# A change to a kernel

A Trainium2 kernel in raw Bass. Each change is traced through the code before it is run; then its result is given, and at the end why.

## The inputs

From the reference program:

~~~python
D_MODEL = 1024
BATCH = 1
SEQ = 256
DEPTH = 2
DEC_BATCH = 1
DEC_SEQ = 256
PAST_LEN = 128
PLE_DIM = 256
N_MIXERS = 2
N_MLA_LAYERS = (DEPTH + 1) // 2
N_GDN_LAYERS = DEPTH // 2
MLA_HEADS = 8
MLA_NOPE_DIM = 128
MLA_ROPE_DIM = 64
MLA_V_DIM = 128
MLA_Q_LORA = 256
MLA_KV_LORA = 128
MLA_IN_DIM = MLA_Q_LORA + MLA_KV_LORA + MLA_ROPE_DIM
ROPE_THETA = 10000.0
Q_BLOCK = 128
GDN_HEADS = 8
GDN_DK = 128
GDN_DV = 128
GDN_CONV = 5
GDN_CHUNK = 64
GDN_QKV_DIM = 2 * GDN_HEADS * GDN_DK + GDN_HEADS * GDN_DV
GDN_IN_DIM = GDN_QKV_DIM + GDN_HEADS * GDN_DV + 4 * GDN_HEADS
N_EXPERTS = 16
D_EXPERT = 1024
EC_CAPACITY_FACTOR = 2
NORM_EPS = 1e-6
kernel_name = 'hybrid_mla_gdn_ec_encoder'
~~~

The reference program's inputs, by name, type and shape:

~~~text
x_prompt: float32 [1, 256, 1024]
x_sample: float32 [1, 256, 1024]
p_prompt: float32 [2, 1, 256, 256]
p_sample: float32 [2, 1, 256, 256]
norm_mix_g: float32 [2, 1024]
norm_ffn_g: float32 [2, 1024]
norm_ple_g: float32 [2, 1024]
final_norm_g: float32 [1024]
mla_w_in: float32 [1, 1024, 448]
mla_q_norm_g: float32 [1, 256]
mla_w_qb: float32 [1, 256, 1536]
mla_kv_norm_g: float32 [1, 128]
mla_w_kvb: float32 [1, 128, 2048]
mla_w_out: float32 [1, 1024, 1024]
gdn_w_in: float32 [1, 1024, 4128]
gdn_conv_w: float32 [1, 5, 3072]
gdn_A_log: float32 [1, 2, 8]
gdn_dt_bias: float32 [1, 2, 8]
gdn_norm_g: float32 [1, 128]
gdn_w_out: float32 [1, 1024, 1024]
moe_w_router: float32 [2, 1024, 16]
moe_w_gate: float32 [2, 16, 1024, 1024]
moe_w_up: float32 [2, 16, 1024, 1024]
moe_w_down: float32 [2, 16, 1024, 1024]
ple_w_proj: float32 [2, 256, 1024]
ple_w_gate: float32 [2, 1024, 1024]
~~~

## The kernel

This version passes the check below. Parts that the changes do not touch are left out, as marked.

~~~python
from contextlib import ExitStack
import numpy as np
import concourse.bass as bass
from concourse import mybir
P = 128
F32 = mybir.dt.float32
U32 = mybir.dt.uint32
ALU = mybir.AluOpType
ACT = mybir.ActivationFunctionType
AX_X = mybir.AxisListType.X
D = 1024
KD = D // P
NS = 2
SEQ = 256
T = NS * SEQ
NJ = T // P
NT = SEQ // P
EPS = 1e-6
HEADS = 8
NOPE, ROPE, DV = 128, 64, 128
# ... lines 21 to 29 left out
HALF = 512
# ... lines 31 to 41 left out
GH = 8
CONV = 5
GQKV = 3 * D
LEVELS = 5
QS = 4
# ... lines 47 to 49 left out
    def __init__(self, sem, name, n, readers, before=None):
        self.name, self.n, self.readers = name, n, readers
        self.filled = before.filled if before else sem(name + "_in_psum")
# ... lines 53 to 56 left out
        self.at = {}
    def full(self, count):
        return self.filled, self.past + count
# ... lines 60 to 64 left out
        before = [x for x in range(i % len(self.readers)) if self.readers[x] == r]
        return self.read[r], self.past_read[r] + (i // len(self.readers)) * per + len(before) + 1
    def wait_read(self, eng, upto):
        need = {}
        for i in range(max(0, upto + 1 - len(self.readers)), upto + 1):
            s, c = self.freed(i)
            need[self.reader(i)] = (s, c)
        for s, c in need.values():
            eng.wait_ge(s, c)
class Ring:
    def __init__(self, first=0, banks=NBANK):
        self.order, self.first, self.banks = [], first, banks
    def add(self, stage, i):
        stage.at[i] = len(self.order)
        self.order.append((stage, i))
    def bank(self, stage, i):
        return self.first + stage.at[i] % self.banks
    def claim(self, pe, stage, i):
        at = stage.at[i] - self.banks
        if at >= 0:
            before, n = self.order[at]
            s, c = before.freed(n)
            pe.wait_ge(s, c)
def trunk_kernel(nc, x_prompt, x_sample, p_prompt, p_sample, norm_mix_g, norm_ffn_g, norm_ple_g,
# ... lines 89 to 92 left out
    with ExitStack() as ctx:
# ... lines 94 to 98 left out
        misc = sb("misc", [P, 6144])
        h = sb("h", [P, NJ, D])
        xn = sb("xn", [P, NJ, D])
        xt = sb("xt", [P, KD, T])
        work = sb("work", [P, D])
        ident = sb("ident", [P, P])
# ... lines 105 to 127 left out
        psum = ctx.enter_context(nc.psum_tensor("banks", [P, NBANK, HALF], F32))
        def slot(n, k, w):
            return ring[:, n, 0:k * w].rearrange("p (k w) -> p k w", k=k)
# ... lines 131 to 173 left out
        qkv = ring[:, 0:3, :].rearrange("p a w -> p (a w)").rearrange("p (c t) -> p c t", c=24)
        knat, vnat, znat = (slot(a, NJ, D).rearrange("p j (h w) -> p j h w", h=GH) for a in (3, 4, 5))
# ... lines 176 to 180 left out
        flat_xt = xt[:, :, :].rearrange("p k t -> p (k t)")
        def units(buf, w):
# ... lines 183 to 191 stand in the diff
        c_t64, c_z6 = units(misc[:, 3072:3584], 64), units(misc[:, 3584:4096], 64)
        c_vn = units(misc[:, 4096:6144], P)
        c_s = [units(work[:, :], P), units(hid_t[:, :, :, :].rearrange("p a b w -> p (a b w)"), P)]
# ... lines 195 to 198 left out
        banks = Ring()
        AV = ["act", "dve"]
        def stage(name, n, readers, add=True, before=None):
            st = Stage(sem, name, n, readers, before)
            if add:
                for i in range(n):
                    banks.add(st, i)
            return st
# ... lines 207 to 214 left out
        s_qrt = stage("q_rope_t", 4, ["dve"], before=s_lt)
        s_sc = stage("scores", 16, ["act"], add=False)
        s_pt = stage("prob_t", 16, ["dve"], add=False)
        s_ot = stage("attn_out", 16, ["act"], add=False)
# ... lines 219 to 224 left out
        def lane(q, a):
# ... lines 226 to 239 stand in the diff
                if p >= 1:
                    for name in ("z5", "du5", "dt5", "z6"):
                        apply_banks.add(core[name], p - 1)
                if p >= 2:
                    for a in range(4):
                        apply_banks.add(core["st" if p % 2 == 0 else "qs"], 4 * (p // 2 - 1) + a)
                if p >= 1:
                    apply_banks.add(core["du6"], p - 1)
                    order = ["vn", "av"] if p % 2 else ["ks", "vn", "av"] if p < QS else ["ks", "qs", "vn", "av"]
                    for name in order:
                        for a in range(4):
                            apply_banks.add(core[name], 4 * ((p - 1) // 2 if name in ("ks", "qs") else p - 1) + a)
        class Layer:
            pass
        def piece(kind, n, kh):
            if kind == "down":
                return (6 * n + 8 if n < NE - 1 else NPIECE - 2) + kh
            first = 6 * n - 2 if n else 0
# ... lines 258 to 274 left out
        for l in range(2):
# ... lines 276 to 279 left out
            if l == 1:
                s_xt1 = stage("xt", KD, AV, before=prev.s_pxt)
# ... lines 282 to 284 left out
                s_qkv = stage("gdn_qkv", 24, ["act"], add=False)
                s_nrm = stage("qk_squares", 4, ["dve"], add=False)
                s_nt = stage("qk_squares_t", 1, ["dve"], add=False)
                for c in range(24):
# ... lines 289 to 293 left out
                    if c in (5, 9, 13, 17):
# ... lines 295 to 311 stand in the diff
            L.s_xt = stage("ffn_xt", KD, AV, before=s_xt1 if l else s_xt0)
            L.s_lg = stage("router", 1, ["dve"], before=prev and prev.s_ib)
# ... lines 314 to 327 left out
        loaded = [sem(f"slot{n}_loaded") for n in range(NSLOT)]
# ... lines 329 to 333 left out
        gdn_in, alog_in = sem("w_ba_in"), sem("alog_in")
        conv_done, silu_q, sq16 = (sem(x) for x in ("conv_done", "qkv_silu", "head_squares"))
        sums_done, kfac_done, lb_done = sem("sums_done"), sem("k_factors"), sem("beta_log")
        ba_exp, ba_dve, fac_done, masks = sem("ba_exp"), sem("ba_dve"), sem("factors"), sem("masks")
        gm_done, atm_done, m32_done, mc_done, u1_init, t1_done, uf_done, t64_done, zeroed = (
# ... lines 339 to 365 left out
        def wait_use(eng, key):
            s, c = use[key]
            eng.wait_ge(s, c)
# ... lines 369 to 444 left out
        def _(pool):
# ... lines 446 to 478 left out
            pool.dma_start(ffn_gains[:, :, :], norm_ffn_g.rearrange("l (a p k) -> p (l a) k", a=2, k=4)).then_inc(tab_in, 16)
# ... lines 480 to 491 stand in the diff
                    if q >= 2:
                        pool.wait_ge(*core["z6"].full(q - 1))
                    for a in range(4):
                        d, s, n, j = lane(q, a)
                        g = fac[:, F_G, j, 8 * d + 4 * f:8 * d + 4 * f + 4].unsqueeze(2).to_broadcast([P, 4, P])
                        pool.tensor_tensor(c_m[q % 2][:, 4 * a:4 * a + 4, :],
# ... lines 498 to 521 stand in the diff
            gdn_pool()
# ... lines 523 to 538 left out
        def norm_act(act, name, j):
            i = norm_no[name]
            for f in range(2):
# ... lines 542 to 544 left out
                act.activation(junk, h[:, j, f * HALF:(f + 1) * HALF], ACT.Square, scale=1.0 / 32, accum_out=s).then_inc(sq_done, 1)
# ... lines 546 to 558 left out
        def xt_out(eng, which, st, row, from_=None):
# ... lines 560 to 570 left out
        def _(act):
# ... lines 572 to 630 left out
            def gdn_act():
# ... lines 632 to 647 left out
                for c in range(25):
                    if c < 24:
                        act.wait_ge(*s_qkv.full(c + 1))
# ... lines 651 to 654 left out
                        act.activation(pad[:, c % 2, :, 2:258],
                                       psum[:, banks.bank(s_qkv, c), :].rearrange("p (s w) -> p s w", s=NS), ACT.Copy).then_inc(s_qkv.freed(c)[0], 1)
                    if c:
                        act.wait_ge(conv_done, c)
                        act.activation(qkv[:, c - 1, :].rearrange("p (s w) -> p s w", s=NS), cacc[:, (c - 1) % 2, :, :],
                                       ACT.Silu).then_inc(silu_q, 1)
                        if c <= 16:
                            act.wait_ge(silu_q, c)
                            if c > 4:
                                act.wait_ge(*s_nrm.full((c - 1) // 4))
                            act.activation(sqb[:, (c - 1) % 4, :], qkv[:, c - 1, :], ACT.Square).then_inc(sq16, 1)
                act.wait_ge(sums_done, 1)
# ... lines 667 to 681 stand in the diff
                    act.wait_ge(*core[name].full(i + 1))
                    return psum[:, ring_.bank(core[name], i), :].rearrange("p (u w) -> p u w", w=w)
                def exp_decay(q, a):
                    d, s, n, j = lane(q, a)
                    src = bank(build_banks, "decay", 4 * q + a, P)
                    if q:
                        act.wait_ge(atm_done, 4 * (q - 1) + a + 1)
                        core["kk"].wait_read(act, 4 * (q - 1) + a)
                    for g in range(4):
                        c = 8 * d + 4 * (q // 2) + g
                        ins = act.activation(c_et[:, 4 * a + g, :], src[:, g, :], ACT.Exp, bias=fac[:, F_LB, j, c:c + 1])
                    ins.then_inc(core["decay"].freed(4 * q + a)[0], 1)
                def start_level(q):
                    if q >= 2:
                        act.wait_ge(*core["dt5"].full(q - 1))
                    act.activation(c_u1[q % 2], diag32[:, :].unsqueeze(1).to_broadcast([P, 16, 32]), ACT.Copy).then_inc(u1_init, 1)
                    core["kk"].wait_read(act, 4 * q + 3)
                    if q:
                        act.wait_ge(t1_done, 5 * (q - 1) + 1)
                    for g in range(4):
                        gs = slice(32 * g, 32 * g + 32)
                        ins = act.activation(c_mc[gs, :, :], c_m[q % 2][gs, :, gs], ACT.Copy)
# ... lines 704 to 719 stand in the diff
                    ins.then_inc(t64_done, 1)
                    if q:
                        act.wait_ge(*core["vn"].full(4 * q))
                    for g in range(4):
                        gs = slice(32 * g, 32 * g + 32)
                        ins = act.activation(c_u[gs, :, gs], c_u1[q % 2][gs, :, :], ACT.Copy)
                    ins.then_inc(uf_done, 1)
                def join64(q):
# ... lines 728 to 730 left out
                    act.activation(c_t64[64:96, :, 32:64], src[64:96, 8:16, :], ACT.Copy).then_inc(core["dt5"].freed(q)[0], 1)
                def keep(ring_, name, i, dst, w):
                    act.activation(dst, bank(ring_, name, i, w), ACT.Copy).then_inc(core[name].freed(i)[0], 1)
                def square_out(f, a):
                    j = lane(2 * f + 1, a)[3]
                    core["qs" if f == 0 else "av"].wait_read(act, a if f == 0 else 12 + a)
# ... lines 737 to 742 left out
                def root_out(f, a):
                    j = lane(2 * f + 1, a)[3]
                    act.wait_ge(o_sq, 16 * f + 4 * a + 4)
# ... lines 746 to 756 stand in the diff
                    if live:
                        spread_u(p, 0)
                    if p:
                        keep(apply_banks, "z5", prev, c_z5, 32)
# ... lines 761 to 771 stand in the diff
                        keep(apply_banks, "z6", prev, c_z6, 64)
                        if p == QS:
# ... lines 774 to 789 stand in the diff
                    if p in (1, 2):
                        exp_decay(p + 1, 1)
# ... lines 792 to 798 left out
                    if p in (1, 2):
                        exp_decay(p + 1, 3)
                    if live:
# ... lines 802 to 809 stand in the diff
# ... lines 810 to 886 left out
        def _(pe):
            def turn_xn(st, name, late=None):
# ... lines 889 to 893 left out
                order = [k for k in range(KD) if banks.bank(st, k) < 6] + [k for k in range(KD) if banks.bank(st, k) >= 6]
# ... lines 895 to 902 left out
            def product(st, i, lhs, rhs, n, cols, after=None, banks=banks):
                banks.claim(pe, st, i)
                for k in range(n):
                    if after:
                        pe.wait_ge(*after.freed(k))
                    mm = pe.matmul(psum[:, banks.bank(st, i), 0:cols], lhs(k), rhs(k), start=(k == 0), stop=(k == n - 1))
                mm.then_inc(st.filled, 1)
# ... lines 910 to 967 left out
            def score_pair(i):
# ... lines 969 to 976 left out
                for qh in range(2):
# ... lines 978 to 980 left out
                    for hd in heads:
                        r0 = ROPE * (hd % 2)
# ... lines 983 to 1011 left out
            def gdn_pe():
# ... lines 1013 to 1015 left out
                for c in range(24):
                    if c % 4 == 0:
                        wait_use(pe, f"gdn_in{c // 4}")
# ... lines 1019 to 1022 left out
                    if c == 2:
                        pe.wait_ge(ba_dve, 3)
                        banks.claim(pe, s_cum, 0)
                        for a, masks_ in enumerate(((TRI_LE, TRI_GE), (TRI_GT, TRI_LT))):
                            for d in range(2):
                                c0 = 32 * (2 * a + d)
                                mm = pe.matmul(psum[:, banks.bank(s_cum, 0), c0:c0 + 32], tri[:, masks_[d], :], fac[:, F_G, :, 8 * d:8 * d + 8],
                                               start=True, stop=True)
                        mm.then_inc(s_cum.filled, 1)
                    if c in (5, 9, 13, 17):
# ... lines 1033 to 1038 left out
                        mm.then_inc(s_nrm.filled, 1)
                    if c == 20:
                        s_nrm.wait_read(pe, 3)
                        banks.claim(pe, s_nt, 0)
# ... lines 1043 to 1060 stand in the diff
                    for g in range(4):
                        o = psum[:, ring_.bank(st, i), g * P:(g + 1) * P]
                        mm = pe.matmul(o, lhs(g), rhs(g), start=True, stop=True)
                    mm.then_inc(st.filled, 1)
                def build_kk(q, a):
                    d, s, n, j = lane(q, a)
                    i, c0, tok = 4 * q + a, GH + 4 * (q // 2), slice(j * P, (j + 1) * P)
                    pe.wait_ge(gm_done, i + 1)
                    build_banks.claim(pe, core["decay"], i)
# ... lines 1070 to 1080 stand in the diff
                        pe.wait_ge(m32_done, 4 * q + 4)
                    level_banks.claim(pe, st, i)
# ... lines 1083 to 1089 stand in the diff
                    pe.wait_ge(t1_done, 5 * q + v + 1)
                    level_banks.claim(pe, st, i)
                    for a in range(4):
                        mm = pe.transpose(psum[:, level_banks.bank(st, i), a * P:(a + 1) * P],
                                          c_t1[q % 2][:, 4 * a:4 * a + 4, :].rearrange("p u w -> p (u w)"), ident[:, :])
                    mm.then_inc(st.filled, 1)
                def level_d(q, v):
# ... lines 1097 to 1099 left out
                    level_banks.claim(pe, st, i)
# ... lines 1101 to 1107 stand in the diff
                    return [(2 * x, 2 * x + 1) if u < 8 else (2 * x + 1, 2 * x) for x in range(2)]
                def part(g):
                    return slice(32 * g, 32 * g + 32)
                def z5(q):
                    st = core["z5"]
                    pe.wait_ge(t1_done, 5 * q + 5)
                    apply_banks.claim(pe, st, q)
                    for u in range(16):
                        for a, b in pairs(u):
                            mm = pe.matmul(psum[part(b), apply_banks.bank(st, q), 32 * u:32 * u + 32],
                                           c_m[q % 2][part(a), u, part(b)], c_t1[q % 2][part(a), u, :], start=True, stop=True)
                    mm.then_inc(st.filled, 1)
                def du5(q):
# ... lines 1121 to 1127 left out
                    mm.then_inc(st.filled, 1)
                def dt5(q):
# ... lines 1130 to 1135 left out
                    mm.then_inc(st.filled, 1)
                lo, hi = slice(0, 64), slice(64, P)
                def z6(q):
# ... lines 1139 to 1146 left out
                    mm.then_inc(st.filled, 1)
                def du6(q):
# ... lines 1149 to 1157 left out
                    mm.then_inc(st.filled, 1)
                def four_heads(q, a):
                    return slice(4 * (q // 2), 4 * (q // 2) + 4)
                def with_state(name, q, a):
                    d, s, n, j = lane(q, a)
                    i, c0 = 4 * (q // 2) + a, (GH if name == "ks" else 0) + 4 * (q // 2)
# ... lines 1164 to 1166 left out
                def new_values(q, a):
# ... lines 1168 to 1171 left out
                    four(apply_banks, "vn", 4 * q + a, lambda g: c_u[:, 4 * a + g, :], lambda g: vnat[:, j, 4 * (q // 2) + g, :])
# ... lines 1173 to 1188 stand in the diff
                    build = p in (1, 2)
                    if live:
                        level_turn(p, 0)
                        level_z(p, 1)
# ... lines 1193 to 1213 stand in the diff
# ... lines 1214 to 1216 left out
                    if live:
                        level_d(p, 2)
# ... lines 1219 to 1225 stand in the diff
                        level_turn(p, 2)
# ... lines 1227 to 1229 left out
                            with_state("ks", prev, a)
# ... lines 1231 to 1236 stand in the diff
                    if live:
# ... lines 1238 to 1240 left out
                            with_state("qs", prev, a)
# ... lines 1242 to 1247 stand in the diff
                        level_turn(p, 3)
                        level_z(p, 4)
# ... lines 1250 to 1259 stand in the diff
                    banks.claim(pe, s_gt, k)
                    for j in range(NJ):
                        mm = pe.transpose(psum[:, banks.bank(s_gt, k), j * P:(j + 1) * P], o_acc[:, j, k, :], ident[:, :])
                    mm.then_inc(s_gt.filled, 1)
                s_gt.wait_read(pe, KD - 1)
# ... lines 1265 to 1269 left out
            for l in LAYERS:
# ... lines 1271 to 1282 left out
                mm.then_inc(L.s_at.filled, 1)
                pe.wait_ge(top_done, l + 1)
                banks.claim(pe, L.s_gt, 0)
                pe.transpose(psum[0:32, banks.bank(L.s_gt, 0), 0:32], topv[:, :], ident[0:32, 0:32]).then_inc(L.s_gt.filled, 1)
# ... lines 1287 to 1298 left out
                def gather(q):
                    for kp in range(4):
# ... lines 1301 to 1309 left out
                        for k in range(2):
                            for s in range(NS):
                                o = psum[:, 6 + kp % 2, k * 256 + s * P:k * 256 + (s + 1) * P]
                                c0 = (2 * kp + k) * P
# ... lines 1314 to 1413 left out
        def _(dve):
# ... lines 1415 to 1555 left out
            def gdn_dve():
# ... lines 1557 to 1582 left out
                for c in range(24):
# ... lines 1584 to 1608 left out
                    if c == 21:
                        dve.wait_ge(*s_nt.full(1))
                        dve.tensor_scalar(sums.rearrange("p j (x g) -> p j x g", g=4),
                                          psum[:, banks.bank(s_nt, 0), :].rearrange("p (j g x) -> p j x g", j=NJ, g=4)[:, :, 0:4, :],
                                          EPS, None, ALU.add).then_inc(s_nt.freed(0)[0], 1)
                        s_nt.wait_read(dve, 0)
# ... lines 1615 to 1621 left out
                dve.tensor_tensor(lb, lb, kfac[:, 1, :, :].unsqueeze(2).to_broadcast([P, NJ, 2, GH]), ALU.subtract).then_inc(lb_done, 1)
                by_chunk = fac[:, F_KG, :, :].rearrange("p (s n) c -> p s (n c)", s=NS)
                for i in range(GH):
# ... lines 1625 to 1631 stand in the diff
                    return psum[:, ring_.bank(core[name], i), :].rearrange("p (u w) -> p u w", w=w)
                def done(name, i, ins):
                    ins.then_inc(core[name].freed(i)[0], 1)
                def make_m(q, a):
                    i, us = 4 * q + a, slice(4 * a, 4 * a + 4)
# ... lines 1637 to 1647 stand in the diff
                    for s, c in ready:
                        dve.wait_ge(s, c)
                    dve.transpose(c_t1[q % 2].rearrange("p u w -> p (u w)"), c_u1[q % 2].rearrange("p u w -> p (u w)")).then_inc(t1_done, 1)
# ... lines 1651 to 1658 left out
                def turn_z(q, v):
                    i = 4 * q + v - 1
                    dve.wait_ge(*core["z"].full(i + 1))
                    done("z", i, dve.transpose(c_zs.rearrange("p a g w -> p (a g w)"), psum[:, level_banks.bank(core["z"], i), :]))
                def merge(q, v):
                    i = 4 * q + v - 1
                    src = bank(level_banks, "d", i, 32)
                    dve.wait_ge(t1_done, 5 * q + v)
                    for d in range(2):
                        us = slice(8 * d, 8 * d + 8)
                        ins = dve.copy_predicated(c_u1[q % 2][:, us, :], block(v, d), src[:, us, :])
                    done("d", i, ins)
                    turn_level(q, [core["d"].freed(i)])
# ... lines 1672 to 1710 left out
                def add_av(q, a):
# ... lines 1712 to 1715 left out
                        done("av", i, dve.tensor_copy(o, src))
                        return
                    core["av"].wait_read(dve, 4 * (q - 1) + 3)
                    if q == 3:
                        core["qs"].wait_read(dve, 4 + a)
                    done("av", i, dve.tensor_tensor(o, o, src, ALU.add))
                def gate_out(f, a):
                    j = lane(2 * f + 1, a)[3]
                    hs = slice(4 * f, 4 * f + 4)
                    dve.wait_ge(o_sqrt, 4 * f + a + 1)
                    link(dve.reciprocal(fac[:, F_Y, j, hs], fac[:, F_Y, j, hs]))
                    for g in range(4):
                        c = 4 * f + g
                        ins = dve.scalar_tensor_tensor(out=o_acc[:, j, c, :], in0=o_acc[:, j, c, :], scalar=fac[:, F_Y, j, c:c + 1],
                                                       in1=znat[:, j, c, :], op0=ALU.mult, op1=ALU.mult)
                    ins.then_inc(gated, 1)
# ... lines 1732 to 1756 stand in the diff
                    if live:
                        merge(p, 2)
# ... lines 1759 to 1765 stand in the diff
                        turn_z(p, 3)
# ... lines 1767 to 1772 stand in the diff
                    if live:
                        merge(p, 3)
# ... lines 1775 to 1792 stand in the diff
# ... lines 1793 to 1933 left out
~~~

## The check

Each version is built for the chip and then run in the instruction-level simulator with its race detector on. The run must end, and the outputs must be finite and agree with the reference within bounds. A version can fail by a data race, a semaphore race, a deadlock, NaN or inf, wrong values, a read of memory that it has not written, or a refusal by the build. The simulator fills memory that was never written with NaN and refuses most reads of bytes that still belong to an earlier tile.

## Change 1, to the kernel above

~~~diff
--- before.py
+++ after.py
@@ -183,9 +183,10 @@
             return buf.rearrange("p (u w) -> p u w", w=w)
         c_m = [units(ring[:, 2, 2048 * a:2048 * a + 2048], P) for a in range(2)]
         c_u, c_et = units(ring[:, 6, 0:2048], P), units(ring[:, 6, 2048:4096], P)
+        flat_xn = xn[:, :, :].rearrange("p j d -> p (j d)")
         c_at = [units(ring[:, 7, 2048 * a:2048 * a + 2048], P) for a in range(2)]
-        c_m32 = units(flat_xt[:, 0:2048], P)
-        c_ux = flat_xt[:, 2048:4096].rearrange("p (a g w) -> p a g w", a=4, g=4)
+        c_m32 = [units(b[:, 0:2048], P) for b in (flat_xn, flat_xt)]
+        c_ux = [b[:, 2048:4096].rearrange("p (a g w) -> p a g w", a=4, g=4) for b in (flat_xn, flat_xt)]
         c_u1, c_t1 = ([units(misc[:, o + 512 * a:o + 512 * a + 512], 32) for a in range(2)] for o in (0, 1024))
         c_zs = misc[:, 2048:2560].rearrange("p (a g w) -> p a g w", a=4, g=4)
         c_mc, c_z5 = units(misc[:, 2560:3072], 32), units(misc[:, 3584:4096], 32)
@@ -226,14 +227,27 @@
             d, s, m = a // 2, a % 2, q % 2
             n = m if d == 0 else 1 - m
             return d, s, n, NT * s + n
+        def masked(q, a):
+            if q == 0:
+                return c_s[a // 2][:, 4 * (a % 2):4 * (a % 2) + 4, :]
+            return c_at[q % 2][:, 4 * a:4 * a + 4, :]
         def core_rings():
+            for i in range(8):
+                apply_banks.add(s_z, i)
+            for st in (s_kt, s_vt):
+                for i in range(GH):
+                    natural_banks.add(st, i)
+            for a in range(4):
+                build_banks.add(core["decay"], a)
+                build_banks.add(core["kk"], a)
             for q in range(QS):
                 for v in range(1, LEVELS):
                     for name in ("ut", "z", "d"):
                         level_banks.add(core[name], 4 * q + v - 1)
-                for a in range(4):
-                    build_banks.add(core["decay"], 4 * q + a)
-                    build_banks.add(core["kk"], 4 * q + a)
+                if q + 1 < QS:
+                    for a in range(4):
+                        build_banks.add(core["decay"], 4 * q + 4 + a)
+                        build_banks.add(core["kk"], 4 * q + 4 + a)
                 for a in range(4):
                     build_banks.add(core["qk"], 4 * q + a)
             for p in range(QS + 1):
@@ -295,17 +309,17 @@
                         banks.add(s_nrm, (c - 5) // 4)
                     if c == 20:
                         banks.add(s_nt, 0)
-                s_z = stage("gdn_z", 8, ["act"], before=s_qkv)
-                s_kt = stage("k_natural", GH, ["dve"], before=s_qrt)
-                s_vt = stage("v_natural", GH, ["act"], before=s_z)
+                s_z = stage("gdn_z", 8, ["act"], add=False, before=s_qkv)
+                s_kt = stage("k_natural", GH, ["dve"], add=False, before=s_qrt)
+                s_vt = stage("v_natural", GH, ["act"], add=False, before=s_ot)
                 follows = {"decay": s_vt, "kk": s_kt, "qk": s_bat, "st": s_cum, "ks": s_ba}
                 core = {name: stage("core_" + name, n, [reader], add=False, before=follows.get(name)) for name, n, reader in (
                     ("decay", 16, "act"), ("kk", 16, "dve"), ("qk", 16, "dve"), ("z", 16, "dve"), ("ut", 16, "act"),
                     ("d", 16, "dve"), ("z5", 4, "act"), ("du5", 4, "dve"), ("dt5", 4, "act"), ("z6", 4, "act"),
                     ("du6", 4, "dve"), ("ks", 8, "dve"), ("vn", 16, "act"), ("av", 16, "dve"), ("qs", 8, "dve"),
                     ("st", 8, "act"))}
-                level_banks, build_banks, apply_banks = Ring(0, 2), Ring(2, 3), Ring(5, 3)
-                core_rings(); print("pos", len(banks.order) % 8, [ (st.name, i, banks.bank(st,i)) for st,i in banks.order[-30:]])
+                level_banks, build_banks, apply_banks, natural_banks = Ring(0, 2), Ring(2, 3), Ring(5, 3), Ring(0, 5)
+                core_rings()
                 s_av = core["av"]
                 s_gt = stage("gdn_out_t", KD, AV, before=s_v)
                 s_go = stage("gdn_proj", 2 * NJ, ["dve"], before=s_mo)
@@ -480,12 +494,8 @@
             pool.dma_start(alog[:, 0, :], gdn_A_log.rearrange("l d h -> (l d h)").partition_broadcast(P)).then_inc(alog_in, 16)
             pool.dma_start(alog[:, 1, :], gdn_dt_bias.rearrange("l d h -> (l d h)").partition_broadcast(P)).then_inc(alog_in, 16)
             def gdn_pool():
-                pool.wait_ge(fac_done, 1)
-                pool.wait_ge(*s_z.full(8))
-                pool.wait_ge(*s_vt.full(GH))
-                for buf in (c_m32, c_u, c_t64):
-                    pool.memset(buf, 0.0)
-                pool.memset(c_ux, 0.0).then_inc(zeroed, 1)
+                pool.wait_ge(*s_xt1.full(KD))
+                pool.memset(flat_xn, 0.0).then_inc(zeroed, 1)
                 pool.wait_ge(zeroed, 1)
                 def decay_terms(q):
                     f = q // 2
@@ -498,24 +508,39 @@
                                            tri[:, TRI_LE if d == 0 else TRI_GE, :].unsqueeze(1).to_broadcast([P, 4, P]),
                                            g, ALU.mult).then_inc(gm_done, 1)
                 def spread_m(q):
-                    if q:
+                    if q >= 2:
                         pool.wait_ge(*core["z"].full(4 * q))
                     core["kk"].wait_read(pool, 4 * q + 3)
                     pool.wait_ge(gm_done, 4 * q + 4)
                     for g in range(4):
                         gs = slice(32 * g, 32 * g + 32)
-                        pool.tensor_copy(c_m32[gs, :, gs], c_m[q % 2][gs, :, gs]).then_inc(m32_done, 1)
+                        pool.tensor_copy(c_m32[min(q, 1)][gs, :, gs], c_m[q % 2][gs, :, gs]).then_inc(m32_done, 1)
                     pool.wait_ge(m32_done, 4 * q + 4)
                 def mask_decay(q):
                     for a in range(4):
                         d, s, n, j = lane(q, a)
                         core["decay"].wait_read(pool, 4 * q + a)
-                        if q >= 2:
-                            pool.wait_ge(*core["av"].full(4 * (q - 2) + a + 1))
-                        pool.tensor_tensor(c_at[q % 2][:, 4 * a:4 * a + 4, :],
+                        if q == 3:
+                            pool.wait_ge(*core["av"].full(4 + a + 1))
+                        pool.tensor_tensor(masked(q, a),
                                            tri[:, TRI_LE if d == 0 else TRI_GE, :].unsqueeze(1).to_broadcast([P, 4, P]),
                                            c_et[:, 4 * a:4 * a + 4, :], ALU.mult).then_inc(atm_done, 1)
-                for q in range(QS):
+                pool.wait_ge(fac_done, 1)
+                pool.wait_ge(*s_vt.full(GH))
+                decay_terms(0)
+                decay_terms(1)
+                pool.memset(c_t64, 0.0)
+                pool.wait_ge(*s_z.full(4))
+                pool.memset(c_u, 0.0).then_inc(zeroed, 1)
+                pool.wait_ge(zeroed, 2)
+                spread_m(0)
+                mask_decay(0)
+                pool.wait_ge(*s_z.full(8))
+                pool.memset(flat_xt, 0.0).then_inc(zeroed, 1)
+                pool.wait_ge(zeroed, 3)
+                spread_m(1)
+                mask_decay(1)
+                for q in range(2, QS):
                     decay_terms(q)
                     spread_m(q)
                     mask_decay(q)
@@ -667,15 +692,15 @@
                 act.activation(kfac[:, 0, :, :], sums[:, :, GH:], ACT.Sqrt).then_inc(kfac_done, 1)
                 act.activation(kfac[:, 1, :, :], sums[:, :, GH:], ACT.Ln).then_inc(kfac_done, 1)
                 act.wait_ge(kfac_done, 2)
-                for i in range(8):
+                def gate_in(i):
                     f, j = i // 4, i % 4
                     act.wait_ge(*s_z.full(i + 1))
-                    act.activation(znat[:, j, 4 * f:4 * f + 4, :], psum[:, banks.bank(s_z, i), :].rearrange("p (h w) -> p h w", h=4),
+                    act.activation(znat[:, j, 4 * f:4 * f + 4, :], psum[:, apply_banks.bank(s_z, i), :].rearrange("p (h w) -> p h w", h=4),
                                    ACT.Silu).then_inc(s_z.freed(i)[0], 1)
-                for i in range(GH):
+                def values_in(i):
                     act.wait_ge(*s_vt.full(i + 1))
                     for j in range(NJ):
-                        ins = act.activation(vnat[:, j, i, :], psum[:, banks.bank(s_vt, i), j * P:(j + 1) * P], ACT.Copy,
+                        ins = act.activation(vnat[:, j, i, :], psum[:, natural_banks.bank(s_vt, i), j * P:(j + 1) * P], ACT.Copy,
                                              scale=kfac[:, 0, j, i:i + 1])
                     ins.then_inc(s_vt.freed(i)[0], 1)
                 def bank(ring_, name, i, w):
@@ -704,16 +729,18 @@
                     ins.then_inc(mc_done, 1)
                 def spread_u(q, v):
                     src = bank(level_banks, "ut", 4 * q + v, 32).rearrange("p (a g) w -> p a g w", a=4)
-                    if q == 0 and v == 0:
-                        act.wait_ge(zeroed, 1)
+                    if q < 2 and v == 0:
+                        act.wait_ge(zeroed, 1 if q == 0 else 3)
                     for h_ in range(4):
                         hs = slice(32 * h_, 32 * h_ + 32)
-                        ins = act.activation(c_ux[hs, :, :, hs], src[hs, :, :, :], ACT.Copy)
+                        ins = act.activation(c_ux[min(q, 1)][hs, :, :, hs], src[hs, :, :, :], ACT.Copy)
                     ins.then_inc(core["ut"].freed(4 * q + v)[0], 1)
                 def end_levels(q):
                     act.wait_ge(t1_done, 5 * q + 5)
                     if q:
                         act.wait_ge(*core["z6"].full(q))
+                    if q == 0:
+                        act.wait_ge(zeroed, 2)
                     for g in range(4):
                         gs, u0 = slice(32 * g, 32 * g + 32), 8 * (g // 2)
                         ins = act.activation(c_t64[gs, :, 32 * (g % 2):32 * (g % 2) + 32], c_t1[q % 2][gs, u0:u0 + 8, :], ACT.Copy)
@@ -746,11 +773,19 @@
                     for c in range(4 * f, 4 * f + 4):
                         ins = act.activation(fac[:, F_Y, j, c:c + 1], fac[:, F_X, j, c:c + 1], ACT.Sqrt, bias=sums[:, j, c:c + 1])
                     ins.then_inc(o_sqrt, 1)
-                s_z.wait_read(act, 7)
+                gate_in(0)
+                for i in range(4):
+                    values_in(i)
+                gate_in(1)
+                for i in range(4, GH):
+                    values_in(i)
+                gate_in(2)
+                gate_in(3)
                 act.wait_ge(lb_done, 1)
                 for a in range(4):
                     exp_decay(0, a)
                 start_level(0)
+                gate_in(4)
                 for p in range(QS + 1):
                     live, prev = p < QS, p - 1
                     m_prev = prev % 2
@@ -761,11 +796,9 @@
                         if p == QS:
                             square_out(0, 0)
                     else:
-                        exp_decay(1, 0)
+                        gate_in(5)
                     if p:
                         join64(prev)
-                    else:
-                        exp_decay(1, 1)
                     if live:
                         spread_u(p, 1)
                     if p:
@@ -774,16 +807,18 @@
                             square_out(0, 1)
                             square_out(0, 2)
                     else:
-                        exp_decay(1, 2)
+                        exp_decay(1, 0)
+                        exp_decay(1, 1)
                     if p >= 2 and p % 2 == 0:
                         for a in range(4):
                             keep(apply_banks, "st", 4 * (p // 2 - 1) + a, c_s[a // 2][:, 4 * (a % 2):4 * (a % 2) + 4, :], P)
-                    if p == 0:
-                        exp_decay(1, 3)
                     if p in (1, 2):
                         exp_decay(p + 1, 0)
                     if live:
                         spread_u(p, 2)
+                    if p == 0:
+                        exp_decay(1, 2)
+                        exp_decay(1, 3)
                     if p and m_prev == 0:
                         for a in (0, 1):
                             keep(apply_banks, "vn", 4 * prev + a, c_vn[:, 4 * a:4 * a + 4, :], P)
@@ -802,8 +837,12 @@
                         spread_u(p, 3)
                     if p + 1 < QS:
                         start_level(p + 1)
+                    if p == 0:
+                        gate_in(6)
                     if live:
                         end_levels(p)
+                    if p == 0:
+                        gate_in(7)
                 square_out(0, 3)
                 for a in range(4):
                     root_out(0, a)
@@ -1043,18 +1082,34 @@
                         for j in range(NJ):
                             mm = pe.transpose(psum[:, banks.bank(s_nt, 0), j * P:(j + 1) * P], head_ss[:, j * P:(j + 1) * P], ident[:, :])
                         mm.then_inc(s_nt.filled, 1)
-                for i in range(8):
+                def gate_part(i, k0, k1):
                     f, j = i // 4, i % 4
-                    if j == 0:
-                        wait_use(pe, f"gdn_in{6 + f}")
-                    product(s_z, i, lambda k: xt[:, k, j * P:(j + 1) * P], lambda k: slot(6 + f, KD, HALF)[:, k, :], KD, HALF)
-                for st, c0 in ((s_kt, GH), (s_vt, 2 * GH)):
-                    pe.wait_ge(silu_q, c0 + GH)
-                    for i in range(GH):
-                        banks.claim(pe, st, i)
+                    if k0 == 0:
+                        if j == 0:
+                            wait_use(pe, f"gdn_in{6 + f}")
+                        apply_banks.claim(pe, s_z, i)
+                    for k in range(k0, k1):
+                        mm = pe.matmul(psum[:, apply_banks.bank(s_z, i), :], xt[:, k, j * P:(j + 1) * P], slot(6 + f, KD, HALF)[:, k, :],
+                                       start=(k == 0), stop=(k == KD - 1))
+                    if k1 == KD:
+                        mm.then_inc(s_z.filled, 1)
+                def natural(st, c0, first):
+                    for i in range(first, first + 4):
+                        pe.wait_ge(silu_q, c0 + i + 1)
+                        natural_banks.claim(pe, st, i)
                         for j in range(NJ):
-                            mm = pe.transpose(psum[:, banks.bank(st, i), j * P:(j + 1) * P], qkv[:, c0 + i, j * P:(j + 1) * P], ident[:, :])
+                            mm = pe.transpose(psum[:, natural_banks.bank(st, i), j * P:(j + 1) * P], qkv[:, c0 + i, j * P:(j + 1) * P], ident[:, :])
                         mm.then_inc(st.filled, 1)
+                s_qkv.wait_read(pe, 23)
+                s_nt.wait_read(pe, 0)
+                natural(s_kt, GH, 0)
+                gate_part(0, 0, KD)
+                natural(s_kt, GH, 4)
+                natural(s_vt, 2 * GH, 0)
+                gate_part(1, 0, KD)
+                natural(s_vt, 2 * GH, 4)
+                gate_part(2, 0, KD)
+                gate_part(3, 0, KD)
                 def four(ring_, name, i, lhs, rhs):
                     st = core[name]
                     ring_.claim(pe, st, i)
@@ -1070,11 +1125,10 @@
                     pe.matmul(psum[:, build_banks.bank(core["decay"], i), :], tri[:, TRI_GT if d == 0 else TRI_LT, :],
                               c_m[q % 2][:, 4 * a:4 * a + 4, :], start=True, stop=True).then_inc(core["decay"].filled, 1)
                     four(build_banks, "kk", i, lambda g: qkv[:, c0 + g, tok], lambda g: qkv[:, c0 + g, tok])
-                def build_qk(q):
-                    for a in range(4):
-                        d, s, n, j = lane(q, a)
-                        c0, tok = 4 * (q // 2), slice(j * P, (j + 1) * P)
-                        four(build_banks, "qk", 4 * q + a, lambda g: qkv[:, GH + c0 + g, tok], lambda g: qkv[:, c0 + g, tok])
+                def build_qk(q, a):
+                    d, s, n, j = lane(q, a)
+                    c0, tok = 4 * (q // 2), slice(j * P, (j + 1) * P)
+                    four(build_banks, "qk", 4 * q + a, lambda g: qkv[:, GH + c0 + g, tok], lambda g: qkv[:, c0 + g, tok])
                 def level_z(q, v):
                     i, st = 4 * q + v - 1, core["z"]
                     if v == 1:
@@ -1083,7 +1137,7 @@
                     b = level_banks.bank(st, i)
                     for u in range(16):
                         r0, c0 = 32 * (u % 4), P * (u // 4)
-                        mm = pe.matmul(psum[r0:r0 + 32, b, c0:c0 + P], c_t1[q % 2][:, u, :], c_m32[:, u, :], start=True, stop=True)
+                        mm = pe.matmul(psum[r0:r0 + 32, b, c0:c0 + P], c_t1[q % 2][:, u, :], c_m32[min(q, 1)][:, u, :], start=True, stop=True)
                     mm.then_inc(st.filled, 1)
                 def level_turn(q, v):
                     i, st = 4 * q + v, core["ut"]
@@ -1101,7 +1155,7 @@
                     b = level_banks.bank(st, i)
                     for a in range(4):
                         for g in range(4):
-                            mm = pe.matmul(psum[32 * g:32 * g + 32, b, a * P:(a + 1) * P], c_zs[:, a, g, :], c_ux[:, a, g, :],
+                            mm = pe.matmul(psum[32 * g:32 * g + 32, b, a * P:(a + 1) * P], c_zs[:, a, g, :], c_ux[min(q, 1)][:, a, g, :],
                                            start=True, stop=True)
                     mm.then_inc(st.filled, 1)
                 def pairs(u):
@@ -1173,16 +1227,14 @@
                 def attend(q, a):
                     core["vn"].wait_read(pe, 4 * q + a)
                     core["qk"].wait_read(pe, 4 * q + a)
-                    four(apply_banks, "av", 4 * q + a, lambda g: c_at[q % 2][:, 4 * a + g, :], lambda g: c_vn[:, 4 * a + g, :])
+                    four(apply_banks, "av", 4 * q + a, lambda g: masked(q, a)[:, g, :], lambda g: c_vn[:, 4 * a + g, :])
                 def new_state(q, a):
                     d, s, n, j = lane(q, a)
                     four(apply_banks, "st", 4 * (q // 2) + a, lambda g: knat[:, j, 4 * (q // 2) + g, :], lambda g: c_vn[:, 4 * a + g, :])
-                s_z.wait_read(pe, 7)
-                s_kt.wait_read(pe, GH - 1)
                 s_vt.wait_read(pe, GH - 1)
                 for a in range(4):
                     build_kk(0, a)
-                build_qk(0)
+                gate_part(4, 0, KD)
                 for p in range(QS + 1):
                     live, prev = p < QS, p - 1
                     odd = prev % 2
@@ -1193,21 +1245,22 @@
                     if p:
                         z5(prev)
                     else:
-                        build_kk(1, 0)
+                        gate_part(5, 0, 5)
                     if live:
                         level_d(p, 1)
                     if p:
                         du5(prev)
                         dt5(prev)
                     else:
-                        build_kk(1, 1)
+                        gate_part(5, 5, KD)
                     if live:
                         level_turn(p, 1)
                         level_z(p, 2)
                     if p:
                         z6(prev)
                     else:
-                        build_kk(1, 2)
+                        gate_part(6, 0, 2)
+                        build_kk(1, 0)
                     if p >= 2:
                         for a in range(4):
                             if p % 2 == 0:
@@ -1219,7 +1272,8 @@
                     if p:
                         du6(prev)
                     else:
-                        build_kk(1, 3)
+                        gate_part(6, 2, 4)
+                        build_kk(1, 1)
                     if build:
                         build_kk(p + 1, 0)
                     if live:
@@ -1231,6 +1285,9 @@
                     elif p:
                         for a in (0, 1):
                             new_values(prev, a)
+                    else:
+                        gate_part(6, 4, 6)
+                        build_kk(1, 2)
                     if build:
                         build_kk(p + 1, 1)
                         build_kk(p + 1, 2)
@@ -1242,6 +1299,9 @@
                     if p:
                         for a in range(4) if odd else (2, 3):
                             new_values(prev, a)
+                    else:
+                        gate_part(6, 6, KD)
+                        build_kk(1, 3)
                     if build:
                         build_kk(p + 1, 3)
                     if live:
@@ -1250,10 +1310,16 @@
                     if p:
                         for a in range(4):
                             attend(prev, a)
-                    if live:
+                    else:
+                        gate_part(7, 0, 4)
+                    if live:
+                        build_qk(p, 0)
+                        build_qk(p, 1)
                         level_d(p, 4)
-                    if p + 1 < QS:
-                        build_qk(p + 1)
+                        if p == 0:
+                            gate_part(7, 4, KD)
+                        build_qk(p, 2)
+                        build_qk(p, 3)
                 core["av"].wait_read(pe, 15)
                 for k in range(KD):
                     pe.wait_ge(gated, NJ if k < 4 else 2 * NJ)
@@ -1625,7 +1691,7 @@
                     dve.wait_ge(*s_kt.full(i + 1))
                     k_fac = by_chunk[:, :, i:i + 25:24].unsqueeze(3).to_broadcast([P, NS, NT, P])
                     dve.tensor_tensor(knat[:, :, i, :].rearrange("p (s n) w -> p s n w", s=NS), k_fac,
-                                      psum[:, banks.bank(s_kt, i), :].rearrange("p (s n w) -> p s n w", s=NS, n=NT),
+                                      psum[:, natural_banks.bank(s_kt, i), :].rearrange("p (s n w) -> p s n w", s=NS, n=NT),
                                       ALU.mult).then_inc(s_kt.freed(i)[0], 1)
                 def bank(ring_, name, i, w):
                     dve.wait_ge(*core[name].full(i + 1))
@@ -1637,11 +1703,10 @@
                     core["decay"].wait_read(dve, i)
                     done("kk", i, dve.scalar_tensor_tensor(out=c_m[q % 2][:, us, :], in0=bank(build_banks, "kk", i, P), scalar=-1.0,
                                                            in1=c_et[:, us, :], op0=ALU.mult, op1=ALU.mult))
-                def make_at(q):
-                    for a in range(4):
-                        i, at = 4 * q + a, c_at[q % 2][:, 4 * a:4 * a + 4, :]
-                        dve.wait_ge(atm_done, i + 1)
-                        done("qk", i, dve.tensor_tensor(at, at, bank(build_banks, "qk", i, P), ALU.mult))
+                def make_at(q, a):
+                    i, at = 4 * q + a, masked(q, a)
+                    dve.wait_ge(atm_done, i + 1)
+                    done("qk", i, dve.tensor_tensor(at, at, bank(build_banks, "qk", i, P), ALU.mult))
                 def block(v, d):
                     return blocks[:, 2 * v + d, :].unsqueeze(1).to_broadcast([P, 8, 32])
                 def turn_level(q, ready):
@@ -1732,25 +1797,20 @@
                 for a in range(4):
                     make_m(0, a)
                 level_0(0)
-                make_at(0)
                 for p in range(QS + 1):
                     live, prev = p < QS, p - 1
                     odd = prev % 2
                     build = p in (1, 2)
                     if live:
                         turn_z(p, 1)
-                    if p == 0:
-                        make_m(1, 0)
                     if live:
                         merge(p, 1)
                     if p:
                         join5(prev)
-                    else:
-                        make_m(1, 1)
                     if live:
                         turn_z(p, 2)
                     if p == 0:
-                        make_m(1, 2)
+                        make_m(1, 0)
                     if p == 3:
                         for a in range(4):
                             add_qs(1, a)
@@ -1759,7 +1819,7 @@
                     if p:
                         join6(prev)
                     else:
-                        make_m(1, 3)
+                        make_m(1, 1)
                     if build:
                         make_m(p + 1, 0)
                     if live:
@@ -1767,6 +1827,8 @@
                     if p and odd:
                         for a in range(4):
                             rhs(prev, a)
+                    if p == 0:
+                        make_m(1, 2)
                     if build:
                         make_m(p + 1, 1)
                         make_m(p + 1, 2)
@@ -1775,18 +1837,21 @@
                     if p == QS:
                         for a in range(4):
                             add_qs(prev, a)
-                    if build:
+                    if p + 1 < QS and (build or p == 0):
                         make_m(p + 1, 3)
                     if live:
                         turn_z(p, 4)
                     if p:
                         for a in range(4):
                             add_av(prev, a)
-                    if live:
-                        merge(p, 4)
                     if p + 1 < QS:
                         level_0(p + 1)
-                        make_at(p + 1)
+                    if live:
+                        make_at(p, 0)
+                        make_at(p, 1)
+                        merge(p, 4)
+                        make_at(p, 2)
+                        make_at(p, 3)
                 for a in range(4):
                     gate_out(0, a)
                 for a in range(4):
~~~

### Trace

1. The diff in order.
 - Views: `flat_xn`; `c_m32` and `c_ux` become pairs over xn and xt.
 - `masked`: q=0 uses `c_s`, the others `c_at`. `core_rings` adds s_z to the apply ring, s_kt/s_vt to a natural ring, and reorders the build ring.
 - Stages: s_z, s_kt, s_vt leave `banks`; s_vt now follows s_ot; `natural_banks` is Ring(0, 5).
 - Pool: memsets are split, `zeroed` reaches 3, and q=0,1 are peeled out of the loop.
 - Act: `gate_in` and `values_in` are interleaved; `exp_decay(1, a)` moves; `zeroed` waits change.
 - PE: `gate_part`, `natural`, per-lane `build_qk`, gate pieces inside p=0.
 - DVE: `make_at(q, a)` per lane, `make_m(1, a)` moved, `level_0(p + 1)` and `merge(p, 4)` reordered.

2. Bank handover. Does natural (banks 0-4) meet old readers? PE first runs `s_qkv.wait_read(pe, 23)` and `s_nt.wait_read(pe, 0)`. s_nrm was awaited at c=20, and older entries were freed by later claims. kt0-4 sit at positions 0-4; kt5 claims kt0; vt4 (position 12) claims kt7. The later `s_vt.wait_read(pe, GH - 1)` covers vt7, so level banks 0-1 and build banks 2-4 start free.

3. Apply ring. s_z occupies positions 0-7 in banks 5-7. Gate 3 claims s_z 0, gate 4 claims 1, gate 7 claims 4. z5(0) is at position 8 and claims s_z 5, which is read in p=0. Gate 5 is split as k 0-4 and 5-7 around `level_d(0, 1)`; that writes bank 0 or 1, so its start flag cannot clear the gate's bank. Closed.

4. Build ring. Positions 0-7 are decay/kk 0-3, 8-15 are decay/kk 4-7, and 16-19 are qk 0-3. PE issues build_kk(0), build_kk(1, 0..3), then build_qk(0, 0..3). For p=1 and p=2 it issues build_kk(p+1) before build_qk(p), as the ring has it. The last trip, p=3, adds only qk 12-15.

5. Semaphore chain. s_z and s_vt now interleave, so sharing one counter would miscount; s_vt moves to s_ot's counter and decay still follows s_vt. Whether a left-out stage also follows s_ot is not printed. Within `banks`, 24 entries vanish, a multiple of 8, so later banks are unchanged.

6. Buffers. Are the v chunks still live under `c_m` (ring slot 2, chunks 16-23)? Pool waits `s_vt.full(GH)` before both decay_terms. Slot 6 holds the gate weights for s_z 0-3: act's `gate_in(3)` precedes `exp_decay(0, a)`, and Pool waits `s_z.full(4)` before clearing c_u. Slot 7 holds those for s_z 4-7: q=0 masks go to c_s, and c_at[1] is written after `s_z.full(8)`. c_s is overwritten by st at p=2, whose fill follows attend(0, a) on PE. xt is cleared after `s_z.full(8)`, xn after `s_xt1.full(KD)`. The q=0 readers of the xn views are level_z and level_d in p=0. What else aliases xn or work is left out.

7. Zeros. c_ux[0] needs `zeroed` 1, c_ux[1] needs 3, and c_t64/c_u need 2 in `end_levels(0)`. All increments are Pool's, one at a time with waits between. Closed.

8. Deadlock in p=0? Act `exp_decay(1, 0)` needs build_kk(1, 0), whose decay4 claims kk2 and kk4 claims decay3, both read. build_kk(1, 1) claims kk3 and decay4; act has read decay4 by then. build_kk(1, 3) claims kk5 and decay6, served by make_m(1, 1) and exp_decay(1, 2). `level_d(0, 3)` needs spread_u(0, 2), which act issues before exp_decay(1, 2). Pool's wait for `s_z.full(8)` comes after mask_decay(0), so make_at(0, a) is supplied. No cycle among the printed lines.

9. DVE tail of p. Before, `merge(p, 4)` preceded `level_0(p + 1)`; now `level_0(p + 1)` comes first, then make_at(p, 0), make_at(p, 1), `merge(p, 4)`. Does the t1_done numbering survive? `turn_level` ends in `.then_inc(t1_done, 1)` and merge calls it. The body of level_0 is left out, but `level_turn` waits `5 * q + v + 1`: for v=0 the first count of each q belongs to level_0, and merges v=1..4 give 5q+2 to 5q+5. merge's own wait `t1_done, 5 * q + v` says the same.

10. Run by hand. level_0(0) gives 1; merges (0,1), (0,2), (0,3) give 2, 3, 4. Then level_0(1) gives 5, and merge(0, 4) gives 6. Act `end_levels(0)` waits `t1_done, 5 * q + 5`, which is 5, meant for merge(0, 4). It now passes on level_0(1)'s transpose into c_t1[1].

11. Does another wait close it? Act before end_levels(0) has spread_u(0, 3) (needs ut 3, from count 4), start_level(1) (needs kk 7 and t1_done 1) and gate_in(6). Its own extra wait is `zeroed` 2. None depends on merge(0, 4). level_0(1) uses what start_level(1) supplied, so the count of 5 arrives while DVE still has two make_at products and the merge ahead. Act reads `c_t1[q % 2]` and then `c_u1[q % 2]`, q=0; merge(0, 4) writes c_u1[0] with copy_predicated and c_t1[0] with the transpose. The Trainium skill states engines run in parallel and are ordered only by semaphores, so these accesses are unordered.

12. Other waits. level_turn(1, 0) waits 6 and merely waits longer. At p=1 and p=2 the swap recurs: end_levels(1) waits 10, which level_0(2) supplies before merge(1, 4). p=3 has no level_0.

13. Forecast: bank rotation and buffer sharing hold in the printed lines. The reordered DVE tail lets act read c_t1[0] and c_u1[0] while the last merge still has to write them. The race detector should report this in p=0; wrong U blocks would follow only afterwards.

Verdict before the run: it fails with a data race (chance of passing: 6 in 100).

### Result

The version failed with a data race.

~~~text
RaceCondition: Single-core race (core 0)
WRITE(misc) without proper synchronization with prior op READ(misc) which is Activation instruction #462, but this WRITE is only synchronized with Activation instructions through #456.
Prior Instruction I-1565 : ACT Activation out=[dt.float32@ring_set+24576:[[32768, 32], [128, 16], [1, 32]]] in=[dt.float32@misc_set:[[6144, 32], [1, 512]], 0, 1, 0] func=ActivationFunctionType.Copy 
Current Instruction I-9432 : DVE CopyPredicated wait:S[t_level_done]>=4 out=[dt.float32@misc_set:[[6144, 128], [1, 256]]] in=[dt.uint8@blocks_set+256:[[320, 128], [0, 8], [1, 32]], dt.float32@banks_set+512:[[4096, 128], [1, 256]]] 
~~~

## Trying a fix

Steps 9 to 11 found it. The message's CopyPredicated I-9432 is `merge(0, 4)`: wait 4, blocks offset 256 = 8 x 32, bank 1. Activation #462, I-1565, is `end_levels(0)` copying `c_u1[0]` into `c_u`, group 0. The repair must restore count 5 to that merge.

~~~diff
--- before.py
+++ after.py
@@ -1845,10 +1845,11 @@
                         for a in range(4):
                             add_av(prev, a)
-                    if p + 1 < QS:
-                        level_0(p + 1)
                     if live:
                         make_at(p, 0)
                         make_at(p, 1)
                         merge(p, 4)
+                    if p + 1 < QS:
+                        level_0(p + 1)
+                    if live:
                         make_at(p, 2)
                         make_at(p, 3)
~~~

`merge(p, 4)` again raises `t1_done` to 5p+5 and `level_0(p + 1)` to 5p+6, so `end_levels` and `level_turn` both wait for their own transpose. PE reaches `level_d(p, 4)` after only qk 0 and 1 of the trip, whose claims are served earlier, so no cycle appears. The remaining risk is a later fault in left-out lines, such as sharing of s_ot's counter or an alias of xn or work. Chance of passing: 83 in 100.

The patched version passed the check.

The pass confirms that order between `merge(p, 4)` and `level_0(p + 1)` was the fault; it was not run on a chip. It is a cure: count 5p+5 belongs to the merge again at p = 0, 1 and 2; at p = 3, which has no `level_0` after it, it never changed hands. Given up is only the early `level_0(p + 1)`, which now stands behind two products and the merge. Restoring count 5 to the merge was one repair and not the only one. With `level_0(p + 1)` kept early, the wait in `end_levels(q)` would be 5q+6 for q below 3 and stay 5q+5 for q = 3. Of the printed waits it is the only one that would need a new count. `z5(q)` for q below 3 stands behind `level_turn(q + 1, 0)` on PE, whose wait of 5q+6 would then name `merge(q, 4)`. The waits of `level_turn`, `start_level` and `merge` keep their producer or name a later one. Waits on `t1_done` in left-out lines would have to be checked too.

## Why change 1 failed

`t1_done` is a plain running count, so a wait on it names a position in DVE's order and not an instruction. The rule comes from `turn_level`, which adds one for each transpose, whichever level or q it serves. In the kernel before the change `merge(p, 4)` stood ahead of `level_0(p + 1)`, so the same line of `end_levels` protected the copies.

By the Trainium skill's overview, engines run in parallel and unsynchronised access to the same memory is a real hazard. A chip could put unmerged blocks into `c_t64` and `c_u` (not run).

The trace in hindsight. The forecast was right. Steps 9 to 11 decided it, and the message confirms the buffer and the two instructions.

Step 9 rested on the left-out body of `level_0`; the pass of the patched version agrees with its count of one for each q but does not print the body. Step 11's remark that `level_0(1)` uses what `start_level(1)` supplied rests on the same body. Step 5's doubt about another stage following `s_ot`, and step 6's about aliases of xn and work, are settled for the simulator, since the patched version keeps those lines. Step 12's repeats at p=1 and p=2 were not reached by the failing run; the patch restores the order there too.

To carry over. When a change swaps two instructions that increment the same running-count semaphore, check for each wait on it which producer now supplies the awaited count. Restore the order, or renumber each wait that the wrong producer can now satisfy too early, unless another wait already gives the order. A wait that became too low races if nothing else orders the accesses. One that became too high is safe for the data but waits longer, and deadlocks if the later producer depends on the waiter; it may also cover another wait that is too low, as `level_turn(q + 1, 0)` covers `z5(q)` here.
